# A change to a kernel

A Trainium2 kernel in raw Bass. Each change is traced through the code before it is run; then its result is given, and at the end why.

## The inputs

From the reference program:

~~~python
D_MODEL = 1024
BATCH = 1
SEQ = 1024
DEPTH = 4
DEC_BATCH = 8
DEC_SEQ = 1
PAST_LEN = 2048
PAGE_SIZE = 128
N_MIXERS = 3
N_A_LAYERS = (DEPTH + 2) // 3
N_B_LAYERS = (DEPTH + 1) // 3
N_C_LAYERS = DEPTH // 3
A_HEADS = 8
A_NOPE = 64
A_ROPE = 32
A_QK = A_NOPE + A_ROPE
A_V = 64
A_Q_LORA = 384
A_KV_LORA = 256
A_WIDTH = A_HEADS * A_V
A_IN = A_Q_LORA + A_KV_LORA + A_ROPE + A_WIDTH
ROPE_THETA = 10000.0
Q_BLOCK = 128
B_EXPAND = 128
B_HEADS = D_MODEL // B_EXPAND
B_DK = B_EXPAND
B_WIDTH = D_MODEL
B_DV = B_WIDTH // B_HEADS
B_CHUNK = 64
C_WIDTH = D_MODEL
C_HEADS = 8
C_BW = C_WIDTH // C_HEADS
C_CONV = 4
C_GATE_C = 8.0
EPS = 1e-6
kernel_name = 'mla_hgrn2_rglru_hybrid_step'
~~~

The reference program's inputs, by name, type and shape:

~~~text
x_prompt: float32 [1, 1024, 1024]
x_sample: float32 [8, 1, 1024]
cache_ckv: float32 [2, 160, 128, 256]
cache_kpe: float32 [2, 160, 128, 32]
page_table: int32 [8, 16]
state_hgrn: float32 [1, 8, 8, 128, 128]
state_conv: float32 [1, 8, 3, 1024]
state_lru: float32 [1, 8, 1024]
norm_g: float32 [4, 1024]
mla_w_in: float32 [2, 1024, 1184]
mla_g_q_lora: float32 [2, 384]
mla_g_kv: float32 [2, 256]
mla_w_uq: float32 [2, 384, 768]
mla_w_ukv: float32 [2, 256, 1024]
mla_g_q: float32 [2, 96]
mla_g_k: float32 [2, 96]
mla_w_out: float32 [2, 512, 1024]
hgrn_w_in: float32 [1, 1024, 4096]
hgrn_lower_bounds: float32 [4, 1024]
hgrn_g_norm: float32 [1, 128]
hgrn_w_out: float32 [1, 1024, 1024]
rglru_w_in: float32 [1, 1024, 2048]
rglru_conv_w: float32 [1, 4, 1024]
rglru_conv_b: float32 [1, 1024]
rglru_w_a: float32 [1, 8, 128, 128]
rglru_b_a: float32 [1, 1024]
rglru_w_x: float32 [1, 8, 128, 128]
rglru_b_x: float32 [1, 1024]
rglru_L: float32 [1, 1024]
rglru_w_out: float32 [1, 1024, 1024]
~~~

## The kernel

This version passes the check below. Parts that the changes do not touch are left out, as marked.

~~~python
from contextlib import ExitStack
import concourse.bass as bass
import numpy as np
from concourse import mybir
F32 = mybir.dt.float32
I32 = mybir.dt.int32
ACT = mybir.ActivationFunctionType
ALU = mybir.AluOpType
AX = mybir.AxisListType
P = 128
D = 1024
KD = D // P
# ... lines 13 to 15 left out
NT = 3
TT = T // NT
# ... lines 18 to 20 left out
NOPE, ROPE, DV = 64, 32, 64
QK = NOPE + ROPE
QL, KVL = 384, 256
NQL, NKV = QL // P, KVL // P
# ... lines 25 to 31 left out
def wait(engine, sem, count):
    if not (isinstance(count, int) and count <= 0):
        engine.wait_ge(sem, count)
def tiles(n=NT):
    return [(t, slice(t * TT, (t + 1) * TT)) for t in range(n)]
# ... lines 37 to 39 left out
class Chip:
    def __init__(self, nc, ctx, dram):
        self.nc, self.dram = nc, dram
# ... lines 43 to 50 left out
        self.ps = ctx.enter_context(nc.psum_tensor("ps", [P, 8, 512], F32))
# ... lines 52 to 55 left out
def load_ln_exp(nc):
    nc.scalar.add_instruction(mybir.InstLoadActFuncSet(name=nc.get_next_instruction_name(),
                                                       engine=mybir.EngineType.Activation,
# ... lines 59 to 81 left out
    def sem(self, name):
        self.sems.append(self.nc.alloc_semaphore(name + self.tag))
        return self.sems[-1]
    def block(self):
        return self.ctx.enter_context(self.nc.Block())
class Norm:
# ... lines 88 to 99 left out
    def square(self, act, m, u):
        if not isinstance(m, int) or m >= 2:
# ... lines 102 to 112 left out
    def sum(self, pe):
        nc, c = self.c.nc, self.c
        for buf, sem, count in ((self.acc, self.accumulated, KD - 2), (self.sq[:, (KD - 1) % 2, :], self.squared, KD)):
            pe.wait_ge(sem, count)
            for t, cols in tiles():
                mm = nc.tensor.matmul(c.ps[:, t, 0:TT], c.ones[:, :], buf[:, cols],
                                      start=(buf is self.acc), stop=(buf is not self.acc))
        mm.then_inc(self.summed, 1)
    def root(self, act):
# ... lines 122 to 126 left out
        nc.scalar.activation(split_tiles(self.rstd[:, :]), c.ps[:, 0:NT, 0:TT], ACT.Ln,
# ... lines 128 to 142 left out
    nc, dram = c.nc, c.dram
# ... lines 144 to 179 left out
def streamed_projection(c, w, blocks, kt, src, drain, norm_layer=None):
    nc = c.nc
    with Stage(c) as st:
# ... lines 183 to 202 left out
        def _(pe):
            def one(m, u, landed, first=False):
                pe.wait_ge(w_landed[u], landed)
                if not first:
                    pe.wait_ge(drained, m - 1)
                for t, cols in tiles():
                    for k in range(kt):
                        mm = nc.tensor.matmul(c.ps[:, NT * u + t, 0:TT], ws[:, u, k, :], src[:, k, cols],
                                              start=(k == 0), stop=(k == kt - 1))
                mm.then_inc(summed, 1)
            for u in range(2):
                one(u, u, 16, first=True)
# ... lines 215 to 223 left out
        def _(dve):
            def one(m, u):
                dve.wait_ge(summed, m + 1)
                drain(m, c.ps[:, NT * u:NT * u + NT, 0:TT]).then_inc(drained, 1)
# ... lines 228 to 251 left out
def split_tiles(ap):
    return ap.rearrange("p (a t) -> p a t", a=NT)
def block_of(buf, m):
    return buf[:, bass.ds(m, 1), :].rearrange("p b (a t) -> p (b a) t", a=NT)
# ... lines 256 to 258 left out
class Mla:
    def __init__(self, st):
        self.z = st.sb("latents", [P, NQL + NKV + NG, T])
        self.cq = self.z[:, 0:NQL, :]
        self.ckv = self.z[:, NQL:NQL + NKV, :]
        self.gate = self.z[:, NQL + NKV:, :]
        self.trig = st.sb("trig", [P, T])
        self.kraw = st.sb("kraw", [P, T])
# ... lines 267 to 271 left out
def latent_norm(nc, c, engine, which, buf, n, width, gain, sq, rstd, s):
    if which == "scalar":
        for k in range(n):
            if k >= 2:
                engine.wait_ge(s["summed"], k - 1)
            nc.scalar.activation(sq[:, k % 2, :], buf[:, k, :], ACT.Square).then_inc(s["squared"], 1)
        engine.wait_ge(s["summed"], n)
        nc.scalar.activation(split_tiles(rstd[:, :]), c.ps[:, NT:2 * NT, 0:TT], ACT.Ln,
                             scale=1.0 / width, bias=c.eps()).then_inc(s["logged"], 1)
        engine.wait_ge(s["logged"], 1)
        nc.scalar.activation(rstd[:, :], rstd[:, :], ACT.Exp, scale=-0.5).then_inc(s["rstd"], 1)
    elif which == "tensor":
        for k in range(n):
            engine.wait_ge(s["squared"], k + 1)
            for t, cols in tiles():
                mm = nc.tensor.matmul(c.ps[:, NT + t, 0:TT], c.ones[:, :], sq[:, k % 2, cols],
                                      start=(k == 0), stop=(k == n - 1))
            mm.then_inc(s["summed"], 1)
    else:
        engine.wait_ge(s["rstd"], 1)
# ... lines 292 to 294 left out
def mla_latents(c, m, j):
    nc, dram = c.nc, c.dram
    with Stage(c) as st:
# ... lines 298 to 303 left out
        loads = st.sem("loads")
# ... lines 305 to 313 left out
        @block.sync
        def _(sp):
            sp.dma_start(wkpe[:, :, :], dram["w_kpe"][j]).then_inc(loads, 16)
            sp.dma_start(m.trig[:, :], dram["trig"]).then_inc(loads, 16)
            sp.dma_start(gql[:, :], dram["g_q_lora"][j]).then_inc(loads, 16)
            sp.dma_start(gkv[:, :], dram["g_kv"][j]).then_inc(loads, 16)
            sp.dma_start(m.wuv[:, :, :], dram["w_uv"][j]).then_inc(loads, 16)
            sp.wait_ge(sem_kv["done"], NKV)
            sp.dma_start(dram["o_ckv"][j], m.ckv).then_inc(stored, 16)
            sp.wait_ge(kpe_done, 1)
            sp.dma_start(dram["o_kpe"][j], m.kraw[NOPE:QK, :]).then_inc(stored, 16)
            sp.wait_ge(stored, 32)
        @block.tensor
        def _(pe):
            latent_norm(nc, c, pe, "tensor", m.ckv, NKV, KVL, gkv, sq, rstd[:, 0, :], sem_kv)
            pe.wait_ge(loads, 16 * 5)
            for t, cols in tiles():
                for k in range(KD):
                    mm = nc.tensor.matmul(c.ps[NOPE:P, t, 0:TT], wkpe[:, k, :], c.h[:, k, cols],
                                          start=(k == 0), stop=(k == KD - 1))
            mm.then_inc(kpe_summed, 1)
            pe.wait_ge(sem_kv["logged"], 1)
            latent_norm(nc, c, pe, "tensor", m.cq, NQL, QL, gql, sq, rstd[:, 1, :], sem_q)
            pe.wait_ge(sem_kv["done"], NKV)
            for tt in range(QT + 1):
                rows = P if tt < QT else NS
                if tt >= 2:
                    pe.wait_ge(v_drained, tt - 1)
                for k in range(NKV):
                    mm = nc.tensor.matmul(c.ps[0:rows, 6 + tt % 2, :], m.ckv[:, k, tt * P:tt * P + rows],
                                          m.wuv[:, k, :], start=(k == 0), stop=(k == NKV - 1))
                mm.then_inc(v_summed, 1)
        @block.scalar
        def _(act):
            load_ln_exp(nc)
            latent_norm(nc, c, act, "scalar", m.ckv, NKV, KVL, gkv, sq, rstd[:, 0, :], sem_kv)
            latent_norm(nc, c, act, "scalar", m.cq, NQL, QL, gql, sq, rstd[:, 1, :], sem_q)
            for tt in range(QT + 1):
                rows = P if tt < QT else NS
                act.wait_ge(v_summed, tt + 1)
                nc.scalar.activation(m.v[0:rows, tt, :], c.ps[0:rows, 6 + tt % 2, :], ACT.Copy) \
                  .then_inc(v_drained, 1)
            for k in range(NG):
                nc.scalar.activation(m.gate[:, k, :], m.gate[:, k, :], ACT.Silu)
        @block.vector
        def _(dve):
            dve.wait_ge(loads, 16 * 5)
            latent_norm(nc, c, dve, "vector", m.ckv, NKV, KVL, gkv, sq, rstd[:, 0, :], sem_kv)
            dve.wait_ge(kpe_summed, 1)
            nc.vector.tensor_tensor(split_tiles(rot[NOPE:QK, 0, :]), c.ps[NOPE:QK, 0:NT, 0:TT],
                                    split_tiles(m.trig[NOPE:QK, :]), ALU.mult).then_inc(kpe_parts, 1)
            nc.vector.tensor_tensor(split_tiles(rot[NOPE:QK, 1, :]), c.ps[QK:P, 0:NT, 0:TT],
                                    split_tiles(m.trig[QK:P, :]), ALU.mult).then_inc(kpe_parts, 1)
            dve.wait_ge(kpe_parts, 2)
            nc.vector.tensor_tensor(m.kraw[NOPE:QK, :], rot[NOPE:QK, 0, :], rot[NOPE:QK, 1, :],
                                    ALU.add).then_inc(kpe_done, 1)
            latent_norm(nc, c, dve, "vector", m.cq, NQL, QL, gql, sq, rstd[:, 1, :], sem_q)
def mla_prompt_attention(c, m, j, o_tok):
    nc, dram = c.nc, c.dram
    with Stage(c) as st:
        wq = st.sb("w_q", [P, 2, NQL, P])
        wk = st.sb("w_k", [P, 2, NKV, NOPE])
        q = st.sb("q", [P, 2, T])
        kn = st.sb("kn", [P, 2, T])
        qraw = st.sb("qraw", [P, T])
        rot = st.sb("rotated", [P, T])
        sq_q = st.sb("sq_q", [P, T])
        sq_k = st.sb("sq_k", [P, T])
        rk = st.sb("rk", [P, T])
        probs = st.sb("probs", [P, 2, SEQ])
        probs_t = st.sb("probs_t", [P, 4, 512])
        causal = st.sb("causal", [P, P])
        gq = st.sb("g_q", [QK, 2])
        gqk = st.sb("g_qk", [QK, 1])
        rq = st.sb("rq", [P, 2, 2 * QT])
        nmax = st.sb("nmax", [P, 2])
        bias = st.sb("bias", [P, 2])
        rowsum = st.sb("rowsum", [P, 4])
        inv = st.sb("inv", [P, 2])
        prod = st.sb("prod", [QK, NS])
# ... lines 394 to 399 stand in the diff
        x_summed = st.sem("x_summed")
        x_taken = st.sem("x_taken")
        q_parts = st.sem("q_parts")
        qraw_done = st.sem("qraw_done")
        sq_q_done = st.sem("sq_q_done")
        sq_k_done = st.sem("sq_k_done")
        q_done = st.sem("q_done")
        rk_logged = st.sem("rk_logged")
        rk_done = st.sem("rk_done")
        kn_done = st.sem("kn_done")
        rq_logged = st.sem("rq_logged")
        rq_done = st.sem("rq_done")
        qs_done = st.sem("qs_done")
        prod_done = st.sem("prod_done")
        scored = st.sem("scored")
        masked = st.sem("masked")
        maxed = st.sem("maxed")
        snew_done = st.sem("snew_done")
        bias_done = st.sem("bias_done")
        exped = st.sem("exped")
        turned = st.sem("turned")
        pt_ready = st.sem("pt_ready")
        pv_read = st.sem("pv_read")
        inverted = st.sem("inverted")
        o_stored = st.sem("o_stored")
        block = st.block()
        NX = 11
        batches = [(qt, b) for qt in range(QT) for b in range(qt // 4 + 1)]
        NB = len(batches)
        of_tile = [[(n, b) for n, (q_, b) in enumerate(batches) if q_ == qt] for qt in range(QT)]
        def heads(engine, attend):
            attend(0, 0, 1)
            with engine.Fori(0, (H - 2) // 2) as i:
                attend(2 * i + 1, 1, 2 * i + 2)
                attend(2 * i + 2, 0, 2 * i + 3)
            attend(H - 1, 1, None)
        def ahead(part, h, u, following, qt):
            if qt < QT:
                part(h, u, qt)
            elif following is not None:
                part(following, 1 - u, qt - QT)
        def place(steps, n):
            if n in steps:
                steps[n]()
        def take_tiles(engine, copy, h):
            def step(n, t, cols):
                def f():
                    engine.wait_ge(x_summed, NX * h + (n + 1))
                    if n == 0:
                        wait(engine, kn_done, h)
                        wait(engine, sq_k_done, h)
                    if n == NT:
# ... lines 452 to 472 stand in the diff
                    load(2 * i + u, u)
        @block.gpsimd
        def _(pool):
            def scale_q(h, u):
                pool.wait_ge(x_taken, 2 * NT * h + 2 * NT)
                wait(pool, sq_q_done, h)
                nc.gpsimd.tensor_tensor(rot[NOPE:QK, :], qraw[QK:P, :], m.trig[QK:P, :], ALU.mult) \
                  .then_inc(q_parts, 1)
                nc.gpsimd.tensor_tensor(qraw[NOPE:QK, :], qraw[NOPE:QK, :], m.trig[NOPE:QK, :], ALU.mult) \
                  .then_inc(q_parts, 1)
                pool.wait_ge(q_parts, 2 * h + 2)
                nc.gpsimd.tensor_tensor(qraw[NOPE:QK, :], qraw[NOPE:QK, :], rot[NOPE:QK, :], ALU.add) \
                  .then_inc(qraw_done, 1)
                pool.wait_ge(qraw_done, h + 1)
                wait(pool, scored, QT * h - QT)
                nc.gpsimd.tensor_tensor(q[0:QK, u, :], qraw[0:QK, :], gqk[:, 0:1].broadcast_to([QK, T]),
                                        ALU.mult).then_inc(q_done, 1)
            pool.wait_ge(gains_done, 1)
            scale_q(0, 0)
            scale_q(1, 1)
            with pool.Fori(1, H // 2) as i:
                for u in range(2):
                    scale_q(2 * i + u, u)
# ... lines 496 to 506 stand in the diff
                def k_tile(t, cols):
                    def f():
# ... lines 509 to 518 stand in the diff
                def k_sums(t, cols):
                    def f():
                        if t == 0:
                            pe.wait_ge(sq_k_done, h + 1)
                            pe.wait_ge(x_taken, 2 * NT * h + 2 * NT)
                        else:
                            pe.wait_ge(rk_logged, NT * h + t)
                        nc.tensor.matmul(X[0:QK, 0:TT], c.ones[0:QK, 0:QK], sq_k[0:QK, cols],
                                         start=True, stop=True).then_inc(x_summed, 1)
                    return f
                def q_sums():
                    pe.wait_ge(rk_logged, NT * h + NT)
                    pe.wait_ge(sq_q_done, h + 1)
                    for qt in range(QT):
                        nc.tensor.matmul(X[:, qt:qt + 1], sq_q[0:QK, qt * P:(qt + 1) * P], c.ones[0:QK, 0:1],
                                         start=True, stop=True)
                    nc.tensor.matmul(X[:, QT:QT + NS], c.ones[0:QK, :], sq_q[0:QK, SEQ:T],
                                     start=True, stop=True).then_inc(x_summed, 1)
                def new_scores():
                    pe.wait_ge(prod_done, h + 1)
                    nc.tensor.matmul(X[:, 0:NS], c.ones[0:QK, :], prod[:, :],
                                     start=True, stop=True).then_inc(x_summed, 1)
                qs = [q_tile(*x) for x in tiles()]
                ks = [k_tile(*x) for x in tiles()]
                rs = [k_sums(*x) for x in tiles()]
                return {0: ks[0], 1: ks[1], 2: ks[2], 3: qs[0], 4: qs[1], 5: qs[2],
                        6: rs[0], 7: rs[1], 8: rs[2], 10: q_sums, 13: new_scores}
            def scores(h, u, qt):
                if qt == 0:
                    pe.wait_ge(q_done, h + 1)
                    pe.wait_ge(kn_done, h + 1)
                wait(pe, exped, QT * h + (qt - 1))
                n = (qt + 1) * P
                for lo in range(0, n, 512):
                    hi = min(n, lo + 512)
                    mm = nc.tensor.matmul(S[qt % 2][:, lo:hi], q[0:QK, u, qt * P:(qt + 1) * P],
                                          kn[0:QK, u, lo:hi], start=True, stop=True)
                mm.then_inc(scored, 1)
            def turn(h, qt):
                pe.wait_ge(exped, QT * h + (qt + 1))
                for n, b in of_tile[qt]:
                    wait(pe, pt_ready, NB * h + (n - 1))
                    for kt in range(4 * b, min(4 * b + 4, qt + 1)):
                        mm = nc.tensor.transpose(c.ps[:, 4 + n % 2, (kt % 4) * P:(kt % 4 + 1) * P],
                                                 probs[:, qt % 2, kt * P:(kt + 1) * P], c.ident[:, :])
                    mm.then_inc(turned, 1)
            def weigh(h, qt):
                wait(pe, o_stored, QT * h + qt)
                for n, b in of_tile[qt]:
                    pe.wait_ge(pt_ready, NB * h + (n + 1))
                    for kt in range(4 * b, min(4 * b + 4, qt + 1)):
                        mm = nc.tensor.matmul(c.ps[:, 6, 0:DV],
                                              probs_t[:, n % 4, (kt % 4) * P:(kt % 4 + 1) * P],
                                              m.v[:, kt, bass.ds(h * DV, DV)],
                                              start=(kt == 0), stop=(kt == qt))
                    mm.then_inc(pv_read, 1)
            def attend(h, u, following):
                steps = {} if following is None else prep(following, 1 - u)
                for qt in range(QT):
                    ahead(scores, h, u, following, qt + 2)
                    place(steps, 2 * qt)
# ... lines 580 to 586 stand in the diff
            scores(0, 0, 1)
            turn(0, 0)
            heads(pe, attend)
        @block.vector
        def _(dve):
            def prep(h, u):
                def keys():
                    dve.wait_ge(rk_done, h + 1)
                    wait(dve, scored, QT * h - QT)
                    nc.vector.tensor_tensor(kn[0:QK, u, :], m.kraw[0:QK, :], rk[0:QK, :], ALU.mult) \
                      .then_inc(kn_done, 1)
                def sample_queries():
                    dve.wait_ge(rq_done, h + 1)
                    dve.wait_ge(q_done, h + 1)
                    wait(dve, x_summed, NX * h)
                    nc.vector.tensor_tensor(qs_now[:, :], q[0:QK, u, SEQ:T], rq[0:QK, u, QT:QT + NS],
                                            ALU.mult).then_inc(qs_done, 1)
                    dve.wait_ge(qs_done, 2 * h + 1)
                    dve.wait_ge(kn_done, h + 1)
                    nc.vector.tensor_tensor(prod[:, :], qs_now[:, :], kn[0:QK, u, SEQ:T],
                                            ALU.mult).then_inc(prod_done, 1)
                    nc.vector.tensor_copy(m.qs[:, bass.ds(h, 1), :].rearrange("p a n -> p (a n)"), qs_now[:, :]) \
                      .then_inc(qs_done, 1)
                def new_scores():
                    dve.wait_ge(x_summed, NX * h + NX)
                    dve.wait_ge(qs_done, 2 * h + 2)
                    nc.vector.tensor_copy(m.snew[:, :, bass.ds(h, 1)].rearrange("p n a -> p (n a)"),
                                          X[:, 0:NS]).then_inc(snew_done, 1)
                takes = take_tiles(dve, nc.vector.tensor_copy, h)
                return {0: takes[0], 2: takes[2], 4: takes[4], 10: keys, 12: sample_queries, 14: new_scores}
            def row_max(h, u, qt):
                b = qt % 2
                diag = S[b][:, qt * P:(qt + 1) * P]
                if qt == 0:
                    dve.wait_ge(rq_done, h + 1)
                dve.wait_ge(scored, QT * h + (qt + 1))
                nc.vector.tensor_tensor(diag, diag, causal[:, :], ALU.add).then_inc(masked, 1)
                dve.wait_ge(masked, QT * h + (qt + 1))
                nc.vector.tensor_reduce(nmax[:, b:b + 1], S[b][:, 0:(qt + 1) * P], AX.X, ALU.max,
                                        negate=True).then_inc(maxed, 1)
                dve.wait_ge(maxed, QT * h + (qt + 1))
                wait(dve, exped, QT * h + (qt - 1))
                nc.vector.tensor_tensor(bias[:, b:b + 1], nmax[:, b:b + 1], rq[:, u, qt:qt + 1],
                                        ALU.mult).then_inc(bias_done, 1)
            def take_turned(h, qt):
                for n, b in of_tile[qt]:
                    width = (min(4 * b + 4, qt + 1) - 4 * b) * P
                    dve.wait_ge(turned, NB * h + (n + 1))
                    wait(dve, pv_read, NB * h + (n - 3))
                    nc.vector.tensor_copy(probs_t[:, n % 4, 0:width], c.ps[:, 4 + n % 2, 0:width]) \
                      .then_inc(pt_ready, 1)
            def attend(h, u, following):
                steps = {} if following is None else prep(following, 1 - u)
                for qt in range(QT):
                    ahead(row_max, h, u, following, qt + 2)
                    place(steps, 2 * qt)
                    ahead(lambda h, u, qt: take_turned(h, qt), h, u, following, qt + 1)
                    place(steps, 2 * qt + 1)
                    dve.wait_ge(exped, QT * h + (qt + 1))
                    nc.vector.reciprocal(inv[:, qt % 2:qt % 2 + 1], rowsum[:, qt % 4:qt % 4 + 1]) \
                      .then_inc(inverted, 1)
                    dve.wait_ge(inverted, QT * h + (qt + 1))
                    dve.wait_ge(pv_read, NB * h + (of_tile[qt][-1][0] + 1))
                    nc.vector.tensor_scalar(o_tok[:, qt, bass.ds(h * DV, DV)], c.ps[:, 6, 0:DV],
                                            inv[:, qt % 2:qt % 2 + 1], None, op0=ALU.mult) \
                      .then_inc(o_stored, 1)
            dve.wait_ge(loads, 32)
            nc.vector.tensor_tensor(gqk[:, :], gq[:, 0:1], gq[:, 1:2], ALU.mult).then_inc(gains_done, 1)
            for f in prep(0, 0).values():
                f()
            row_max(0, 0, 0)
            row_max(0, 0, 1)
            take_turned(0, 0)
            heads(dve, attend)
        @block.scalar
        def _(act):
            load_ln_exp(nc)
            def prep(h, u):
                def q_squares():
                    act.wait_ge(qraw_done, h + 1)
                    wait(act, x_summed, NX * h)
                    nc.scalar.activation(sq_q[0:QK, :], qraw[0:QK, :], ACT.Square).then_inc(sq_q_done, 1)
                def k_squares():
                    act.wait_ge(x_taken, 2 * NT * h + NT)
                    nc.scalar.activation(sq_k[0:QK, :], m.kraw[0:QK, :], ACT.Square).then_inc(sq_k_done, 1)
                def k_log(t, cols):
                    def f():
                        act.wait_ge(x_summed, NX * h + (2 * NT + t + 1))
                        if t == 0:
                            wait(act, kn_done, h)
                        nc.scalar.activation(rk[0:QK, cols], X[0:QK, 0:TT], ACT.Ln, scale=1.0 / QK,
                                             bias=c.eps(QK)).then_inc(rk_logged, 1)
                    return f
                def k_exp():
                    act.wait_ge(rk_logged, NT * h + NT)
                    nc.scalar.activation(rk[0:QK, :], rk[0:QK, :], ACT.Exp, scale=-0.5).then_inc(rk_done, 1)
                def q_log():
                    act.wait_ge(x_summed, NX * h + (NX - 1))
                    wait(act, exped, QT * h - QT)
                    wait(act, qs_done, 2 * h - 2)
                    nc.scalar.activation(rq[:, u, :], X[:, 0:2 * QT], ACT.Ln, scale=1.0 / QK,
                                         bias=c.eps()).then_inc(rq_logged, 1)
                def q_exp():
                    act.wait_ge(rq_logged, h + 1)
                    nc.scalar.activation(rq[:, u, :], rq[:, u, :], ACT.Exp, scale=-0.5,
                                         bias=c.const[:, C_LNSCALE:C_LNSCALE + 1]).then_inc(rq_done, 1)
                takes = take_tiles(act, lambda out, x: nc.scalar.activation(out, x, ACT.Copy), h)
                rs = [k_log(*x) for x in tiles()]
                return {1: [takes[1]], 3: [takes[3]], 4: [k_squares], 5: [takes[5]], 6: [rs[0]], 7: [rs[1]],
                        8: [rs[2], k_exp], 9: [q_squares], 10: [q_log], 11: [q_exp]}
            def exponentials(h, u, qt):
                act.wait_ge(bias_done, QT * h + (qt + 1))
                if qt >= 2:
                    act.wait_ge(turned, NB * h + (of_tile[qt - 2][-1][0] + 1))
                else:
                    wait(act, turned, NB * h + (of_tile[QT - 2 + qt][-1][0] + 1 - NB))
                wait(act, inverted, QT * h + (qt - 3))
                n = (qt + 1) * P
                nc.scalar.activation(probs[:, qt % 2, 0:n], S[qt % 2][:, 0:n], ACT.Exp,
                                     scale=rq[:, u, qt:qt + 1], bias=bias[:, qt % 2:qt % 2 + 1],
                                     accum_out=rowsum[:, qt % 4:qt % 4 + 1]).then_inc(exped, 1)
            def attend(h, u, following):
                steps = {} if following is None else prep(following, 1 - u)
                for qt in range(QT):
                    ahead(exponentials, h, u, following, qt + 2)
                    for n in (2 * qt, 2 * qt + 1):
                        for f in steps.get(n, []):
                            f()
            for fs in prep(0, 0).values():
                for f in fs:
                    f()
            exponentials(0, 0, 0)
            exponentials(0, 0, 1)
            heads(act, attend)
def mla_sample_attention(c, m, j):
    nc, dram = c.nc, c.dram
    with Stage(c) as st:
        nat = st.sb("pages", [P, 2, PAGES, NAT])
        RING = 4
        lat_t = st.sb("latents_t", [P, RING, NKV, PAGE])
        kpe_t = st.sb("kpe_t", [ROPE, RING, PAGE])
        wukt = st.sb("w_uk_t", [NOPE, H, KVL])
        wuk = st.sb("w_uk_all", [P, NKV, H * NOPE])
        table = st.sb("page_table", [1, NS * PAGES], I32)
        qlat = st.sb("latent_queries", [P, NKV, NS, H])
        qpe = st.sb("rope_queries", [ROPE, NS, H])
        sq = st.sb("key_squares", [P, 2, H * NOPE])
        kk = st.sb("kpe_squares", [P, 2, PAGES, ROPE])
        kks = st.sb("kpe_sums", [P, 2, PAGES])
        ss = st.sb("sums", [P, 2, PAGES, H])
        rk = st.sb("rk", [P, PAGES, H])
        sc = st.sb("scores", [P, PAGES, H])
        pr = st.sb("probs", [P, PAGES, H])
        mx = st.sb("max", [P, H])
        top = st.sb("top", [H, 1])
        diag = st.sb("diag", [H, H])
        mall = st.sb("max_all", [P, H])
        pnew = st.sb("new_prob", [P, H])
        lsum = st.sb("row_sums", [P, H])
        ltot = st.sb("total", [P, H])
        part = st.sb("new_part", [P, NKV, H])
        ckvs = st.sb("new_latents", [P, NS, NKV])
        loads = st.sem("loads")
        wk_landed = st.sem("wk_landed")
        nat_landed = [st.sem("nat_landed0"), st.sem("nat_landed1")]
        ring_landed = [st.sem(f"ring_landed{r}") for r in range(RING)]
        q_summed = st.sem("q_summed")
# ... lines 754 to 786 left out
        def sequences(engine, pages, tail):
# ... lines 788 to 790 left out
            with engine.Fori(1, (NS - 2) // 2) as i:
# ... lines 792 to 800 left out
        def _(sp):
            sp.dma_start(table[:, :], dram["page_table"]).then_inc(loads, 16)
            sp.dma_start(wukt[:, :, :], dram["w_uk_t"][j]).then_inc(wk_landed, 16)
            sp.dma_start(wuk[:, :, :], dram["w_uk_all"][j]).then_inc(wk_landed, 16)
            sp.wait_ge(loads, 16)
# ... lines 806 to 824 left out
        def _(pool):
            def kpe_squares(b, u):
                pool.wait_ge(nat_landed[u], 16 * PAGES * ((b - u) // 2 + 1) if isinstance(b, int)
# ... lines 828 to 837 left out
        def _(pe):
# ... lines 839 to 858 left out
            def pages(b, u, steps):
                for p in range(PAGES):
# ... lines 861 to 869 left out
                    cols = slice(p * H, (p + 1) * H)
                    for k in range(NKV):
                        nc.tensor.matmul(SC[u][:, cols], lat_t[:, r, k, :],
                                         qlat[:, k, bass.ds(b, 1), :].rearrange("p a h -> p (a h)"),
                                         start=(k == 0), stop=False)
                    nc.tensor.matmul(SC[u][:, cols], kpe_t[:, r, :],
# ... lines 876 to 879 left out
            for h in range(H):
                for k in range(NKV):
                    mm = nc.tensor.matmul(c.ps[:, 4 + k, h * NS:(h + 1) * NS], wukt[:, h, k * P:(k + 1) * P],
                                          m.qs[0:NOPE, h, :], start=True, stop=True)
# ... lines 884 to 914 left out
        def _(dve):
            def tail(b, u):
                def finish_scores():
# ... lines 918 to 923 left out
                    nc.vector.tensor_reduce(mx[:, :], sc[:, :, :].rearrange("p a h -> p h a"), AX.X, ALU.max) \
# ... lines 925 to 929 left out
                def top_score():
                    dve.wait_ge(mx_turned, b + 1)
                    nc.vector.tensor_reduce(top[:, :], SMALL[0:H, 0:P], AX.X, ALU.max).then_inc(top_done, 1)
# ... lines 933 to 944 left out
                def page_sums():
                    dve.wait_ge(pr_done, 2 * b + 2)
                    nc.vector.tensor_reduce(lsum[:, :], pr[:, :, :].rearrange("p a h -> p h a"), AX.X, ALU.add) \
# ... lines 948 to 969 left out
            def pages(b, u, steps):
                for p in range(PAGES):
# ... lines 972 to 974 left out
                    nc.vector.tensor_reduce(ss[:, u, p, :], sq[:, p % 2, :].rearrange("p (h d) -> p h d", h=H),
                                            AX.X, ALU.add).then_inc(ssum, 1)
                    run(steps, p)
                dve.wait_ge(kk_done, b + 1)
                nc.vector.tensor_reduce(kks[:, u, :], kk[:, u, :, :], AX.X, ALU.add).then_inc(kks_done, 1)
# ... lines 980 to 985 left out
            for k in range(NKV):
# ... lines 987 to 989 left out
                nc.vector.tensor_copy(ckvs[:, :, k], m.ckv[:, k, SEQ:T])
            nc.vector.tensor_copy(qpe[:, :, :].rearrange("p n h -> p h n"), m.qs[NOPE:QK, :, :]) \
# ... lines 992 to 1041 left out
def heads_in_pairs(engine, head):
    head(0, 0, 1)
    with engine.Fori(0, (H - 2) // 2) as i:
# ... lines 1045 to 1047 left out
def hgrn_lower_bound(c, layer, lb, olb):
    nc, dram = c.nc, c.dram
    with Stage(c) as st:
# ... lines 1051 to 1054 left out
        loads = st.sem("loads")
# ... lines 1056 to 1059 left out
        def _(sp):
            sp.dma_start(raw[:, :, :], dram["hgrn_bounds"]).then_inc(loads, 16)
        @block.vector
        def _(dve):
# ... lines 1064 to 1069 left out
            dve.wait_ge(loads, 16)
            step(nc.vector.tensor_reduce(top[:, :], raw[:, :, :].rearrange("p l k -> p k l"), AX.X, ALU.max))
# ... lines 1072 to 1074 left out
            step(nc.vector.tensor_reduce(tot[:, :], raw[:, :, :].rearrange("p l k -> p k l"), AX.X, ALU.add))
            step(nc.vector.reciprocal(inv[:, :], tot[:, :]))
            step(nc.vector.tensor_reduce(tot[:, :], raw[:, 1:layer + 1, :].rearrange("p l k -> p k l"),
                                         AX.X, ALU.add))
# ... lines 1079 to 1085 left out
def hgrn_heads(c, out, lb, olb):
    nc, dram = c.nc, c.dram
    NU = 12
    QSCALE = P ** -0.5
    with Stage(c) as st:
# ... lines 1091 to 1112 left out
        loads = st.sem("loads")
# ... lines 1114 to 1157 left out
        def _(sp):
            sp.dma_start(att[:, :, :], dram["hgrn_masks"]).then_inc(loads, 16)
            sp.dma_start(sel[:, :, :], dram["sel"]).then_inc(loads, 16)
            sp.dma_start(gn[:, :], dram["hgrn_g_norm"]).then_inc(loads, 16)
            def weights(h, first=False):
                for n in range(4):
                    if not first:
# ... lines 1165 to 1167 left out
            def head(h, following):
# ... lines 1169 to 1171 left out
                if not isinstance(h, int):
# ... lines 1173 to 1183 left out
            weights(0, first=True)
# ... lines 1185 to 1191 left out
        def _(pe):
            def unit(h, n):
                kind, t = divmod(n, 3)
                bank = c.ps[:, 4 + n % 2, :]
# ... lines 1196 to 1198 left out
                if KINDS[kind] != "i":
                    for kk in range(KD):
                        mm = nc.tensor.matmul(bank[:, 0:TT], ws[:, kind, kk, :], c.h[:, kk, t * TT:(t + 1) * TT],
                                              start=(kk == 0), stop=(kk == KD - 1))
                else:
                    for e in range(3):
                        tt = 3 * t + e
                        rows = P if tt < QT else NS
                        for kk in range(KD):
                            mm = nc.tensor.matmul(bank[0:rows, e * P:(e + 1) * P],
# ... lines 1209 to 1211 left out
            def head(h, u, following):
# ... lines 1213 to 1224 left out
                for a in range(CHUNKS):
                    cols = slice(a * P, (a + 1) * P)
                    mm = nc.tensor.matmul(pair(0)[:, a, :], k[:, cols], q[:, cols], start=True, stop=True)
                mm.then_inc(att_summed, 1)
                wait(pe, rs_logged, NT * h)
# ... lines 1230 to 1278 left out
                for t, cols in tiles():
                    if t == 2:
                        pe.wait_ge(rs_logged, NT * h + 1)
                    nc.tensor.matmul(c.ps[:, 6 + t % 2, 0:TT], c.ones[:, :], gl[:, cols],
                                     start=True, stop=True).then_inc(ss_summed, 1)
            pe.wait_ge(loads, 48)
# ... lines 1285 to 1288 left out
        def _(act):
            def drain_unit(h, u, n):
                kind, t = divmod(n, 3)
                bank = c.ps[:, 4 + n % 2, :]
                act.wait_ge(unit_summed, NU * h + (n + 1))
                if KINDS[kind] != "i":
                    place = {"f": 0, "q": 1, "g": 2}[KINDS[kind]]
                    nc.scalar.activation(raw[:, place, t * TT:(t + 1) * TT], bank[:, 0:TT], ACT.Copy) \
                      .then_inc(unit_drained, 1)
                    return
                if t == 2:
                    nc.scalar.activation(v[0:NS, u, QT, :], bank[0:NS, 2 * P:3 * P], ACT.Copy)
                full = 3 if t < 2 else 2
                nc.scalar.activation(v[:, u, 3 * t:3 * t + full, :],
                                     bank[:, 0:full * P].rearrange("p (a n) -> p a n", a=full), ACT.Copy) \
# ... lines 1304 to 1310 left out
            def forget_key_query(h):
                act.wait_ge(unit_drained, NU * h + 2 * NT)
# ... lines 1313 to 1326 left out
            def head(h, u, following):
# ... lines 1328 to 1363 left out
                for t, cols in tiles():
                    act.wait_ge(ss_summed, NT * h + (t + 1))
                    nc.scalar.activation(rs[:, cols], c.ps[:, 6 + t % 2, 0:TT], ACT.Ln, scale=1.0 / P,
                                         bias=c.eps()).then_inc(rs_logged, 1)
                act.wait_ge(rs_logged, NT * h + NT)
# ... lines 1369 to 1401 left out
        def _(dve):
# ... lines 1403 to 1409 left out
            def head(h, u, following):
                dve.wait_ge(ln_done, h + 1)
                for a in range(CHUNKS):
                    cols = slice(a * P, (a + 1) * P)
                    nc.vector.tensor_tensor_scan(b[:, cols], c.ones[:, :], gl[:, cols], 0.0,
# ... lines 1415 to 1488 left out
            dve.wait_ge(loads, 48)
# ... lines 1490 to 1503 left out
def rglru_decay_rate(c, m8, p8):
    nc, dram = c.nc, c.dram
    with Stage(c) as st:
# ... lines 1507 to 1512 left out
        loads = st.sem("loads")
# ... lines 1514 to 1517 left out
        def _(sp):
            sp.dma_start(lam[:, :], dram["rg_lam"]).then_inc(loads, 16)
# ... lines 1520 to 1525 left out
        def _(dve):
# ... lines 1527 to 1532 left out
            dve.wait_ge(loads, 16)
# ... lines 1534 to 1549 left out
def rglru_heads(c, out, m8, p8):
    nc, dram = c.nc, c.dram
    NU = 6
    PRE = CONV - 1
    with Stage(c) as st:
# ... lines 1555 to 1573 left out
        loads = st.sem("loads")
# ... lines 1575 to 1596 left out
        R, I = c.ps[:, 2:2 + NT, 0:TT], c.ps[:, 5:5 + NT, 0:TT]
        @block.sync
        def _(sp):
            sp.dma_start(convw[:, :, :], dram["rg_small"]).then_inc(loads, 16)
            sp.dma_start(sconv[:, :, :, :], dram["state_conv"]).then_inc(loads, 16)
            sp.dma_start(slru[:, :, :], dram["state_lru"]).then_inc(loads, 16)
            def weights(h, u, first=False):
                for n in range(2):
                    if not first:
# ... lines 1606 to 1611 left out
            weights(0, 0, first=True)
# ... lines 1613 to 1623 left out
        def _(pe):
            def unit(h, n):
# ... lines 1626 to 1629 left out
                for kk in range(KD):
                    mm = nc.tensor.matmul(c.ps[:, n % 2, 0:TT], ws[:, kind, kk, :], c.h[:, kk, t * TT:(t + 1) * TT],
                                          start=(kk == 0), stop=(kk == KD - 1))
                mm.then_inc(unit_summed, 1)
            def head(h, u, following):
# ... lines 1635 to 1639 left out
                for e, done in enumerate((r_done, i_done)):
                    wait(pe, done, h)
                    for t, cols in tiles():
                        mm = nc.tensor.matmul(c.ps[:, 2 + NT * e + t, 0:TT], wg[:, u, e, :], y[:, cols],
# ... lines 1644 to 1652 left out
        def _(act):
            def drain_unit(h, u, n):
# ... lines 1655 to 1660 left out
                dst = (xb if kind == 0 else graw)[:, u, lo + t * TT:lo + (t + 1) * TT]
                nc.scalar.activation(dst, c.ps[:, n % 2, 0:TT], ACT.Copy).then_inc(unit_drained, 1)
            def head(h, u, following):
# ... lines 1664 to 1669 left out
                act.wait_ge(loads, 48)
# ... lines 1671 to 1708 left out
        def _(dve):
# ... lines 1710 to 1751 left out
            dve.wait_ge(loads, 48)
# ... lines 1753 to 1762 left out
    nc, dram = c.nc, c.dram
# ... lines 1764 to 1787 left out
def shape_constants(past):
# ... lines 1789 to 1792 left out
    trig[NOPE:QK] = np.concatenate([np.cos(ang), np.cos(ang)])
# ... lines 1794 to 1798 left out
    return {
# ... lines 1800 to 1803 left out
        "causal": np.where(r[None, :] <= r[:, None], 0.0, -1e30).astype(np.float32),
    }
def layouts(i):
# ... lines 1807 to 1816 left out
    uq = np.concatenate([uq, uq[..., NOPE + half:], uq[..., NOPE:NOPE + half]], axis=3).reshape(nl, QL, H * P)
    ukv = a["mla_w_ukv"].reshape(nl, KVL, H, NOPE + DV)
    uk, uv = ukv[..., :NOPE].reshape(nl, KVL, H * NOPE), ukv[..., NOPE:].reshape(nl, KVL, H * DV)
    out = {
# ... lines 1821 to 1827 left out
        "w_uk": stack(lambda w: weight_blocks(w, NOPE), uk),
        "w_uk_all": stack(lambda w: weight_blocks(w, H * NOPE)[0], uk),
        "w_uk_t": uk.reshape(nl, KVL, H, NOPE).transpose(0, 3, 2, 1),
        "w_uv": stack(lambda w: weight_blocks(w, H * DV)[0], uv),
        "g_qk": np.stack([a["mla_g_q"], a["mla_g_k"]], axis=-1),
# ... lines 1833 to 1856 left out
def kernel(**inputs):
# ... lines 1858 to 1865 left out
    arrays, dram = layouts(inputs), {}
    for name, a in arrays.items():
        dram[name] = nc.dram_tensor("in_" + name, a.shape, mybir.dt.from_np(a.dtype), kind="ExternalInput").ap()
    for name, shape in outs.items():
        dram[name] = nc.dram_tensor(name, shape, F32, kind="ExternalOutput").ap()
# ... lines 1871 to 1873 left out
    ckv = r["o_ckv"].transpose(0, 3, 2, 1).reshape(nl, T, KVL)
    kpe = r["o_kpe"].transpose(0, 2, 1)
    return (x[:SEQ].reshape(1, SEQ, D), x[SEQ:].reshape(NS, 1, D),
            ckv[:, :SEQ].reshape(nl, 1, SEQ, KVL), kpe[:, :SEQ].reshape(nl, 1, SEQ, ROPE),
            ckv[:, SEQ:].reshape(nl, NS, 1, KVL), kpe[:, SEQ:].reshape(nl, NS, 1, ROPE),
# ... lines 1879 to 1882 left out
~~~

## The check

Each version is built for the chip and then run in the instruction-level simulator with its race detector on. The run must end, and the outputs must be finite and agree with the reference within bounds. A version can fail by a data race, a semaphore race, a deadlock, NaN or inf, wrong values, a read of memory that it has not written, or a refusal by the build. The simulator fills memory that was never written with NaN and refuses most reads of bytes that still belong to an earlier tile.

## Change 1, to the kernel above

~~~diff
--- before.py
+++ after.py
@@ -394,6 +394,8 @@
         qs_now = st.sb("qs_now", [QK, NS])
         S = [c.ps[:, 0:2, :].rearrange("p a n -> p (a n)"), c.ps[:, 2:4, :].rearrange("p a n -> p (a n)")]
         X = c.ps[:, 7, :]
+        def bank(h, n):
+            return c.ps[:, n if isinstance(h, int) and h == 0 else 7, :]
         loads = st.sem("loads")
         w_landed = [st.sem("w_landed0"), st.sem("w_landed1")]
         gains_done = st.sem("gains_done")
@@ -452,21 +454,21 @@
                         wait(engine, q_done, h)
                         wait(engine, sq_q_done, h)
                     if n < NT:
-                        copy(m.kraw[0:NOPE, cols], X[0:NOPE, 0:TT]).then_inc(x_taken, 1)
+                        copy(m.kraw[0:NOPE, cols], bank(h, n)[0:NOPE, 0:TT]).then_inc(x_taken, 1)
                     else:
-                        copy(qraw[:, cols], X[:, 0:TT]).then_inc(x_taken, 1)
+                        copy(qraw[:, cols], bank(h, n)[:, 0:TT]).then_inc(x_taken, 1)
                 return f
             return [step(n, *tiles()[n % NT]) for n in range(2 * NT)]
         @block.sync
         def _(sp):
-            sp.dma_start(causal[:, :], dram["causal"]).then_inc(loads, 16)
-            sp.dma_start(gq[:, :], dram["g_qk"][j]).then_inc(loads, 16)
             def load(h, u):
                 for slot, w in ((wq, dram["w_uq"][j]), (wk, dram["w_uk"][j])):
                     sp.dma_start(slot[:, u, :, :], w[bass.ds(h, 1)].rearrange("a p k m -> p (a k) m")) \
                       .then_inc(w_landed[u], 16)
-            for u in range(2):
-                load(u, u)
+            load(0, 0)
+            sp.dma_start(gq[:, :], dram["g_qk"][j]).then_inc(loads, 16)
+            sp.dma_start(causal[:, :], dram["causal"]).then_inc(loads, 16)
+            load(1, 1)
             with sp.Fori(1, H // 2) as i:
                 for u in range(2):
                     sp.wait_ge(x_summed, 2 * NX * i + (NX * u - 2 * NX + 2 * NT))
@@ -496,11 +498,13 @@
         @block.tensor
         def _(pe):
             def prep(h, u):
+                first = isinstance(h, int) and h == 0
                 def q_tile(t, cols):
                     def f():
-                        pe.wait_ge(x_taken, 2 * NT * h + (NT + t))
+                        if not first:
+                            pe.wait_ge(x_taken, 2 * NT * h + (NT + t))
                         for k in range(NQL):
-                            mm = nc.tensor.matmul(X[:, 0:TT], wq[:, u, k, :], m.cq[:, k, cols],
+                            mm = nc.tensor.matmul(bank(h, NT + t)[:, 0:TT], wq[:, u, k, :], m.cq[:, k, cols],
                                                   start=(k == 0), stop=(k == NQL - 1))
                         mm.then_inc(x_summed, 1)
                     return f
@@ -509,10 +513,10 @@
                         if t == 0:
                             wait(pe, snew_done, h)
                             pe.wait_ge(w_landed[u], 16 * h + (32 - 16 * u))
-                        else:
+                        elif not first:
                             pe.wait_ge(x_taken, 2 * NT * h + t)
                         for k in range(NKV):
-                            mm = nc.tensor.matmul(X[0:NOPE, 0:TT], wk[:, u, k, :], m.ckv[:, k, cols],
+                            mm = nc.tensor.matmul(bank(h, t)[0:NOPE, 0:TT], wk[:, u, k, :], m.ckv[:, k, cols],
                                                   start=(k == 0), stop=(k == NKV - 1))
                         mm.then_inc(x_summed, 1)
                     return f
@@ -580,7 +584,6 @@
                     ahead(lambda h, u, qt: turn(h, qt), h, u, following, qt + 1)
                     place(steps, 2 * qt + 1)
                     weigh(h, qt)
-            pe.wait_ge(loads, 32)
             for f in prep(0, 0).values():
                 f()
             scores(0, 0, 0)
~~~

### Trace

1. The diff in order.
 - Hunk 1: new `bank(h, n)`, which is PSUM bank n when h is the Python integer 0 and bank 7 otherwise.
 - Hunk 2a: the six copies in `take_tiles` read `bank(h, n)` instead of `X`. They write `m.kraw` and `qraw` and increment `x_taken`.
 - Hunk 2b: sync DMA order becomes `load(0, 0)`, `gq`, `causal`, `load(1, 1)`. Semaphores are `w_landed[u]` and `loads`.
 - Hunk 3: `q_tile` drops its `x_taken` wait for head 0 and writes `bank(h, NT + t)`, banks 3 to 5.
 - Hunk 4: `k_tile` drops its `x_taken` wait for head 0, t = 1 and 2, and writes banks 0 to 2.
 - Hunk 5: `pe.wait_ge(loads, 32)` leaves the PE stream.

2. Shapes and banks. There are 1024 prompt columns plus NS = 8, so T = 1032 and TT = 344. That is 344 * 4 = 1376 bytes, inside one 2 KiB bank. Each tile opens with `start=(k == 0)` in its own bank, so no group clears another's bits. K tiles write partitions 0 to 63 and q tiles all 128. PE writes PSUM from SBUF, and DVE and ACT read PSUM, all legal.

3. Do producer and consumer name the same bank? `ks[t]` writes n = t and `takes[t]` reads n = t. `qs[t]` writes n = 3 + t and `takes[3 + t]` reads the same. For h = 1, `isinstance(1, int) and h == 0` is false, giving bank 7 on both sides. A loop expression also gives bank 7. The names agree on every trip.

4. Can head 0's new banks meet later users? Banks 0 to 3 are S, first written by `scores(0, 0, 0)`, which waits `q_done` 1. Pool increments that after `pool.wait_ge(x_taken, 6)`. Six increments exist for head 0, so all six reads are over by then. Banks 4 and 5 are written by `turn`, after `exped` 1, itself after scores. The first X write, `rs[0]`, waits `x_taken` 6. Those uses are closed by the full count of 6. The preceding stage's use of these banks depends on the end of `Stage` and the block, whose lines are left out; nothing is claimed there.

5. DMA order. `k_tile` for h = 0, u = 0 waits `w_landed[0]` >= 32, both weights of slot 0. For h = 1, u = 1 it waits 16 + 16 = 32 on the other semaphore. `loads` totals 32 and DVE waits all 32, so the order of the two DMAs does not matter. `load(2, 0)` waits `x_summed` >= 22 - 22 + 6 = 6, after the last use of slot 0 by `qs[2]`.

6. The removed PE wait. Operands of PE are weights, latents, `c.ones`, `c.ident`, `q`, `kn`, `sq_q`, `sq_k`, `prod`, probabilities and `m.v`. None is `gq` or `causal`. The `gq` product is reached through `gains_done` and `q_done`. Nothing on PE loses an ordering there.

7. What did the removed `x_taken` waits do besides protecting bank 7? They made the takes strictly alternate. Before: matmul 1 waits x_taken 1, matmul 2 waits 2, matmul 3 waits 3, and so on. Take n could start only after take n - 1 had incremented, although DVE owns takes 0, 2, 4 (`{0: takes[0], 2: takes[2], 4: takes[4]}`) and ACT owns 1, 3, 5. So x_taken = 3 meant exactly takes 0, 1, 2. Now for head 0 PE issues six tiles with no wait on `x_taken`, and `x_summed` climbs to 6 on its own.

8. Who waits below 6? In `prep(0, 0)`, ACT runs `takes[1]`, `takes[3]`, `k_squares`, `takes[5]`. `k_squares` has `act.wait_ge(x_taken, 2 * NT * h + NT)`, which is 3, then reads `m.kraw[0:QK, :]`, all 1032 columns. Its need is takes 0, 1 and 2.

9. Run by hand. ACT starts take 1 at x_summed 2 and take 3 at x_summed 4; neither waits on DVE. Meanwhile DVE stands at `dve.wait_ge(loads, 32)`, behind `gq` and `causal`, now issued after head 0's weights. With ACT's two done, x_taken = 2. DVE finishes take 0 and x_taken = 3. ACT's wait passes while take 2 has yet to write `kraw[0:64, 688:1032]`. Alternatively a fast DVE supplies takes 0 and 2 and ACT one, reaching 3 by other increments. The wait at 3 can be met by different sets of increments from two engines that nothing orders.

10. Does another line order take 2 before the square? Take 3 waits `x_summed` 4, which shows matmul 2 complete, not the copy of its result by DVE. `kn_done` and `sq_k_done` waits at h = 0 vanish through `count <= 0`. ACT takes no other wait before the square. The Trainium skill's architecture overview says engines run in parallel and synchronize only through semaphores, so nothing closes it. The consequence is also a data race on `kraw`, with stale columns squared into `sq_k`.

11. Later heads. From h = 1 the PE waits return: `ks[1]` waits 7, `ks[2]` 8, `qs[0]` 9. The takes alternate again, and ACT's wait for 9 names takes 0 to 2 of that head. Head 0 ended at exactly 6, because `rs[0]` waited for it. The fault is confined to head 0's prologue. No deadlock appears: all six increments arrive.

12. Weighing. The bank choice, DMA order and PE `loads` removal hold. The mid-count wait on `x_taken` does not: two engines increment it unordered and ACT waits for 3 of 6. The ambiguity exists on every schedule and is likely met at the wait, ahead of the read of `kraw` that turns it into a data race. The forecast is a semaphore race, with the data race on `m.kraw` as the close alternative.

Verdict before the run: it fails with a semaphore race (chance of passing: 4 in 100).

### Result

The version failed with a semaphore race.

~~~text
SemaphoreRace: Activation (I-2520) waits for semaphore $137 x_taken_4 >= 3, which can be met by DVE (I-1625) (incremented it to 1), Activation (I-2516) (incremented it to 2), DVE (I-1627) (incremented it to 3) and also by DVE (I-1625) (incremented it to 1), Activation (I-2516) (incremented it to 2), Activation (I-2518) (incremented it to 4): on hardware the wait may pass after either.
~~~

## Trying a fix

Steps 8 and 9 found it. The Activation wait I-2520 on `x_taken_4 >= 3` is `k_squares` of head 0; DVE's I-1625 and I-1627 and Activation's I-2516 meet it, or I-1625, I-2516 and Activation's I-2518, which is `takes[3]`, without I-1627.

~~~diff
--- before.py
+++ after.py
@@ -671,5 +671,5 @@
                     nc.scalar.activation(sq_q[0:QK, :], qraw[0:QK, :], ACT.Square).then_inc(sq_q_done, 1)
                 def k_squares():
-                    act.wait_ge(x_taken, 2 * NT * h + NT)
+                    act.wait_ge(x_taken, 2 * NT * h + 2 * NT)
                     nc.scalar.activation(sq_k[0:QK, :], m.kraw[0:QK, :], ACT.Square).then_inc(sq_k_done, 1)
                 def k_log(t, cols):
@@ -696,5 +696,5 @@
                 takes = take_tiles(act, lambda out, x: nc.scalar.activation(out, x, ACT.Copy), h)
                 rs = [k_log(*x) for x in tiles()]
-                return {1: [takes[1]], 3: [takes[3]], 4: [k_squares], 5: [takes[5]], 6: [rs[0]], 7: [rs[1]],
+                return {1: [takes[1]], 3: [takes[3]], 5: [takes[5], k_squares], 6: [rs[0]], 7: [rs[1]],
                         8: [rs[2], k_exp], 9: [q_squares], 10: [q_log], 11: [q_exp]}
             def exponentials(h, u, qt):
~~~

The square now waits for all six takes, and the next head's takes are ordered behind `sq_k_done`, so only one set of increments meets the count. `takes[5]` must precede the wait, or ACT would block itself; the new order does that. In later heads `qs[2]` already waits for takes 0 to 4, so no circular wait appears. The other waits of head 0 also ask for 6. A hidden second fault in the borrowed banks is the remaining risk. Chance of passing: 91 in 100.

The patched version passed the check.

The pass confirms that a full count of 6 names one set of takes; the data race never showed by itself, and the patched version was not run on a chip. The patch cures the fault with more order than needed: in every head the square now also waits for takes 3 to 5, which write `qraw`, so that overlap is given up. A counter of its own for the three `m.kraw` copies would avoid this.

## Why change 1 failed

For a wait for at least a count on a semaphore whose increments are all 1, as here, an uncounted increment is safe only when it is ordered after the wait or after the increments that the wait counted. The message states the same fault: on hardware the wait may pass after either set. Before the change, the PE's own waits on `x_taken` ordered take 3 after take 2. A chip could be harmed (not run): `k_squares` may read `m.kraw` columns 688 to 1031 before take 2 writes them.

The trace in hindsight. The forecast was right. Steps 7 to 10 decided it, and the two ways to 3 in step 9 fit the message. Step 4 left the preceding stage's use of the banks open because those lines are left out; the patched version passes with the same `bank` function, which settles it for the simulator only. The data race on `m.kraw` named in step 10 follows from the same lost order, but the failing run stopped at the semaphore race. In the patched version the wait for 6 covers take 2.

To carry over. When per-step waits are dropped because each tile now has its own buffer, recheck every wait on the shared counter below its final value: if two engines increment it, those waits may also have been what fixed which increments a partial count stands for.
